# A change to a kernel

A Trainium2 kernel in Tile for eight cores. Each change is traced through the code before it is run; then its result is given, and at the end why.

## The inputs

From the reference program:

~~~python
D_MODEL = 1024
BATCH = 1
SEQ = 512
DEPTH = 1
DIFF_HEADS = 4
DIFF_QK_DIM = 64
DIFF_V_DIM = 2 * DIFF_QK_DIM
DIFF_WIDTH = DIFF_HEADS * DIFF_V_DIM
MOBA_HEADS = 8
MOBA_HEAD_DIM = 64
MOBA_WIDTH = MOBA_HEADS * MOBA_HEAD_DIM
MOBA_BLOCK = 256
MOBA_TOPK = 3
MOBA_Q_CHUNK = 16
MIX_WIDTH = DIFF_WIDTH + MOBA_WIDTH
IN_WIDTH = 4 * DIFF_WIDTH + 4 * MOBA_WIDTH
N_BUCKETS = 32
MAX_DISTANCE = 128
N_BIAS_HEADS = DIFF_HEADS + MOBA_HEADS
Q_BLOCK = 128
NORM_EPS = 1e-6
SUBLN_EPS = 1e-5
NEG = -1e30
kernel_name = "hymba_diff_moba_hybrid"
_drawn_inputs = setup_float32
def setup_float32(seed: int = 0) -> dict:
    key = jax.random.key(0)
    ks = jax.random.split(key, 8)
    x = jax.random.normal(ks[0], (BATCH, SEQ, D_MODEL), jnp.float32)
    norm_pre_g = 1.0 + 0.02 * jax.random.normal(ks[1], (DEPTH, D_MODEL), jnp.float32)
    w_in = jax.random.normal(ks[2], (DEPTH, D_MODEL, IN_WIDTH), jnp.float32) * D_MODEL ** -0.5
    diff_lambda = 0.1 * jax.random.normal(ks[3], (DEPTH, 4, DIFF_QK_DIM), jnp.float32)
    diff_subln_g = 1.0 + 0.02 * jax.random.normal(ks[4], (DEPTH, DIFF_V_DIM), jnp.float32)
    w_out = jax.random.normal(ks[5], (DEPTH, MIX_WIDTH, D_MODEL), jnp.float32) * MIX_WIDTH ** -0.5
    norm_post_g = 1.0 + 0.02 * jax.random.normal(ks[6], (DEPTH, D_MODEL), jnp.float32)
    rel_bias = 0.2 * jax.random.normal(ks[7], (N_BUCKETS, N_BIAS_HEADS), jnp.float32)
    return {"x": x, "norm_pre_g": norm_pre_g, "w_in": w_in, "diff_lambda": diff_lambda,
            "diff_subln_g": diff_subln_g, "w_out": w_out, "norm_post_g": norm_post_g,
            "rel_bias": rel_bias}
def setup_float32(seed=0):
    import zlib
    import numpy as np
    out = dict(_drawn_inputs(seed))
    spreads = {}
    factors = {'diff_lambda': 8.0, 'diff_subln_g': 4.119, 'norm_post_g': 3.88}
    for name, (base, spread) in spreads.items():
        noise = np.random.default_rng([zlib.crc32(name.encode()), seed]).standard_normal(out[name].shape)
        drawn = base * np.exp(spread * noise) if base else spread * noise
        out[name] = __import__('jax').numpy.asarray(drawn.astype(out[name].dtype))
    for name, factor in factors.items():
        out[name] = (out[name] * factor).astype(out[name].dtype)
    return out
def setup_inputs():
    return {k: jnp.asarray(v).astype(jnp.bfloat16) for k, v in setup_float32(0).items()}
~~~

## The kernel

This version passes the check below.

~~~python
import math
import numpy as np
from concourse import bass, mybir
F32 = mybir.dt.float32
BF16 = mybir.dt.bfloat16
ALU = mybir.AluOpType
ACT = mybir.ActivationFunctionType
GROUPS = [list(range(8))]
NEG = -1.0e30
N_BUCKETS, MAX_DISTANCE = 32, 128
def input_shard_spec():
    return {"w_in": (None, None, "core_a")}
def _bucket(n):
    n = np.maximum(n, 0)
    exact = N_BUCKETS // 2
    nf = np.maximum(n, 1).astype(np.float32)
    large = exact + (
        np.log(nf / np.float32(exact), dtype=np.float32)
        / np.float32(math.log(MAX_DISTANCE / exact))
        * np.float32(N_BUCKETS - exact)
    ).astype(np.int32)
    return np.where(n < exact, n, np.minimum(large, N_BUCKETS - 1))
def _bias_table():
    dist = np.arange(255, -128, -1)
    t = np.zeros((33, 383), np.float32)
    ok = dist >= 0
    t[_bucket(dist)[ok], np.nonzero(ok)[0]] += 1.0
    t[31, ok] -= 1.0
    t[32, ~ok] = 1.0
    return t
def _role_table():
    t = np.zeros((8, 27), np.float32)
    for r in range(8):
        diff = r < 4
        t[r, :3] = [-0.5, 1.0, 0.0] if diff else [0.0, 0.0, 1.0]
        for c in range(2):
            t[r, 3 + 12 * c + (r if diff else 2 * r - 4 + c)] = 1.0
    return t
def kernel(tc, ins, outs):
    with (
        tc.sbuf_pool(name="const", bufs=1) as cp,
        tc.sbuf_pool(name="work", bufs=2) as wp,
        tc.psum_pool(name="psA", bufs=4) as psA,
        tc.psum_pool(name="psP", bufs=2) as psP,
        tc.psum_pool(name="psO", bufs=2) as psO,
        tc.manual_schedule(),
    ):
        hT = [cp.tile([128, 2, 4, 8, 32], BF16, name=f"hT{c}") for c in range(2)]
        oT = [cp.tile([128, 8, 32], BF16, name=f"oT{c}") for c in range(2)]
        gat = [cp.tile([128, 8, 256], BF16, name=f"gat{c}") for c in range(2)]
        with tc.collective(
            replica_groups=GROUPS, shared_outs=[t[:] for t in hT + oT + gat], sems=8
        ) as cc:
            _body(tc, ins, outs[0], cp, wp, psA, psP, psO, cc, hT, oT, gat)
def _body(tc, ins, out, cp, wp, psA, psP, psO, cc, hT, oT, gat):
    nc = tc.nc
    x, w_in, w_out = ins["x"], ins["w_in"], ins["w_out"]
    bias_tab = nc.inline_tensor(_bias_table(), name="bias_tab")
    role_tab = nc.inline_tensor(_role_table(), name="role_tab")
    LAM0 = 0.8 - 0.6 * math.exp(0.0)
    AX = mybir.AxisListType.X
    def const(value, name, dtype=F32, shape=(128, 1)):
        t = cp.tile(list(shape), dtype, name=name)
        nc.vector.memset(t[:], value)
        return t
    xt = cp.tile([128, 2, 256], BF16, name="xt")
    w = cp.tile([128, 8, 4, 128], BF16, name="w")
    wo = cp.tile([128, 8, 1024], BF16, name="wo")
    w_view = w_in[0].rearrange("(n p h) (i c) -> p n (h i) c", n=4, h=2, i=4)
    def load_w(eng, col, n):
        eng.dma_start(
            out=w[:, 2 * n : 2 * n + 2].rearrange("p h i c -> p (h i) c"),
            in_=w_view[:, n, :, bass.ds(col, 128)],
        )
    pid_s = nc.sync.partition_id()
    pid_a = nc.scalar.partition_id()
    x_view = x[0].rearrange("(c r) (n f) -> n r c f", c=2, n=4)
    row0 = nc.sync.snap(pid_s * 32)
    for c in range(2):
        nc.sync.dma_start(out=xt[:, c, :], in_=x_view[:, bass.ds(row0, 32), c, :])
    col_a = nc.scalar.snap((pid_a % 4) * 128)
    load_w(nc.scalar, col_a, 0)
    g_pre = cp.tile([128, 8], BF16, name="g_pre")
    nc.sync.dma_start(
        out=g_pre[:].rearrange("p (n h) -> p n h", h=2),
        in_=ins["norm_pre_g"][0].rearrange("(n p h) -> p n h", n=4, h=2),
        allow_slow_non_contiguous=True,
    )
    col_s = nc.sync.snap((pid_s % 4) * 128)
    load_w(nc.sync, col_s, 1)
    role = cp.tile([128, 27], F32, name="role")
    nc.sync.dma_start(out=role[:], in_=role_tab[bass.ds(pid_s, 1), :].broadcast_to([128, 27]))
    relb = cp.tile([32, 12], BF16, name="relb")
    nc.sync.dma_start(out=relb[:], in_=ins["rel_bias"][:, :])
    btab = cp.tile([33, 383], F32, name="btab")
    nc.sync.dma_start(out=btab[:], in_=bias_tab[:])
    load_w(nc.sync, col_s, 2)
    load_w(nc.sync, col_s, 3)
    lamp = cp.tile([128, 4, 64], BF16, name="lamp")
    nc.sync.dma_start(out=lamp[:], in_=ins["diff_lambda"][0:1].broadcast_to([128, 4, 64]))
    subg = cp.tile([128, 1], BF16, name="subg")
    nc.sync.dma_start(
        out=subg[:], in_=ins["diff_subln_g"][0:1, :].rearrange("o p -> p o"),
        allow_slow_non_contiguous=True,
    )
    gpost = cp.tile([128, 256], BF16, name="gpost")
    for n in range(4):
        nc.sync.dma_start(
            out=gpost[32 * n : 32 * n + 32, :],
            in_=ins["norm_post_g"][0:1, 256 * n : 256 * n + 256].broadcast_to([32, 256]),
        )
    ones = const(1.0, "ones", BF16, (128, 128))
    one = const(1.0, "one")
    nc.scalar.preload_act_table_set("natural_log_exp_and_others")
    ident = cp.tile([128, 128], BF16, name="ident")
    nc.gpsimd.affine_select(
        out=ident[:], in_=ones[:], pattern=[[-1, 128]], compare_op=ALU.is_equal,
        fill=0.0, base=0, channel_multiplier=1,
    )
    junkw = const(0.0, "junkw", BF16, (128, 512))
    eps6 = const(1e-6, "eps6")
    eps5 = const(1e-5, "eps5")
    mean = const(1.0 / 128.0, "mean", BF16, (128, 128))
    relb16 = cp.tile([33, 2], BF16, name="relb16")
    nc.vector.memset(relb16[32:33, :], NEG)
    qz = [cp.tile([128, 2, 256], BF16, name=f"qz{c}") for c in range(2)]
    for c in range(2):
        nc.vector.memset(qz[c][64:128, 0, :], 0.0)
        nc.vector.memset(qz[c][0:64, 1, :], 0.0)
    id32 = cp.tile([128, 32], F32, name="id32")
    nc.vector.tensor_reduce(
        out=id32[:], in_=ident[:].rearrange("p (n a) -> p a n", n=4), axis=AX, op=ALU.add
    )
    comb = cp.tile([128, 4, 32], BF16, name="comb")
    nc.vector.tensor_scalar(
        out=comb[:], in0=id32[:].unsqueeze(1).broadcast_to([128, 4, 32]),
        scalar1=1.0 / 1024.0, scalar2=None, op0=ALU.mult,
    )
    comb2 = comb[:].rearrange("p n a -> p (n a)")
    def heat(k):
        for _ in range(k):
            hw = psO.tile([128, 512], F32, name="o")
            nc.tensor.matmul(hw[:], lhsT=ones[:], rhs=junkw[:], start=True, stop=True)
    def power(name, ss, eps, expo):
        t = wp.tile(list(ss.shape), F32, name=name + "_t")
        nc.scalar.activation(t[:], ss, ACT.Ln, bias=eps[:])
        r = wp.tile(list(ss.shape), F32, name=name + "_r")
        nc.scalar.activation(r[:], t[:], ACT.Exp, scale=expo)
        return r
    heat(7)
    ssx = wp.tile([128, 2], BF16, name="ssx")
    junk = wp.tile([128, 2, 256], F32, name="xj")
    with nc.allow_low_precision(reason="partial sums of squares feed a bf16 matmul"):
        nc.scalar.activation(junk[:, 0, :], xt[:, 0, :], ACT.Square, accum_out=ssx[:, 0:1])
        nc.vector.tensor_tensor_reduce(
            out=junk[:, 1, :], in0=xt[:, 1, :], in1=xt[:, 1, :], scale=1.0, scalar=0.0,
            op0=ALU.mult, op1=ALU.add, accum_out=ssx[:, 1:2],
        )
    sx = psA.tile([128, 2], F32, name="bank")
    nc.tensor.matmul(sx[:], lhsT=comb2, rhs=ssx[:], start=True, stop=True)
    heat(1)
    rx = power("rx", sx[:], eps6, -0.5)
    hs = [cp.tile([128, 2, 4, 32], BF16, name=f"hs{c}") for c in range(2)]
    tps = []
    for c in range(2):
        dx = wp.tile([128, 128], BF16, name="dx")
        nc.vector.tensor_scalar(
            out=dx[:], in0=ident[:], scalar1=rx[:, c : c + 1], scalar2=None, op0=ALU.mult
        )
        tp = psP.tile([128, 2, 128], F32, name="pt")
        tps.append(tp)
        for hh in range(2):
            nc.tensor.matmul(
                tp[:, hh, :], lhsT=xt[:, c, hh::2], rhs=dx[:],
                start=(hh == 0), stop=True, skip_group_check=True,
            )
    for c in range(2):
        nc.vector.tensor_tensor(
            out=hs[c][:], in0=tps[c][:].rearrange("p h (n a) -> p h n a", n=4),
            in1=g_pre[:].rearrange("p (n h) -> p h n", h=2).unsqueeze(3).broadcast_to([128, 2, 4, 32]),
            op=ALU.mult,
        )
        dst = hT[c][:].rearrange("p h n r a -> p (h n) r a")
        inc = cc.remote_dma_broadcast_einops(
            dst, hs[c][:].rearrange("p h n a -> p (h n) a"),
            remote_sem=cc.sems[c], repeat="R p f a -> S p f R a",
        )
        cc.wait_inc(cc.sems[c], inc, acquire=[dst])
    pick = wp.tile([32, 2, 12], F32, name="pick")
    nc.vector.tensor_tensor(
        out=pick[:], in0=relb[:].unsqueeze(1).broadcast_to([32, 2, 12]),
        in1=role[0:32, 3:27].rearrange("p (c h) -> p c h", c=2), op=ALU.mult,
    )
    with nc.allow_low_precision(reason="one of the twelve terms is nonzero"):
        nc.vector.tensor_reduce(out=relb16[0:32, :], in_=pick[:], axis=AX, op=ALU.add)
    btab16 = cp.tile([33, 383], BF16, name="btab16")
    nc.scalar.copy(btab16[:], btab[:])
    vp = psA.tile([2, 383], F32, name="bank")
    nc.tensor.matmul(vp[:], lhsT=relb16[:], rhs=btab16[:], start=True, stop=True)
    vec = cp.tile([2, 383], BF16, name="vec")
    nc.scalar.copy(vec[:], vp[:])
    bS = cp.tile([128, 2, 256], BF16, name="bS")
    for c in range(2):
        src = vec[c : c + 1, 127:128]
        nc.scalar.dma_start(
            out=bS[:, c, :], in_=bass.AP(src.tensor, src.offset, [src.ap[0], [-1, 128], [1, 256]])
        )
    heat(7)
    expo, flag, nflag = (role[:, k : k + 1] for k in range(3))
    lprod = cp.tile([128, 2, 64], F32, name="lprod")
    nc.gpsimd.tensor_tensor(out=lprod[:], in0=lamp[:, 0::2, :], in1=lamp[:, 1::2, :], op=ALU.mult)
    lsum = cp.tile([128, 2], F32, name="lsum")
    nc.vector.tensor_reduce(out=lsum[:], in_=lprod[:], axis=AX, op=ALU.add)
    lexp = cp.tile([128, 2], F32, name="lexp")
    nc.scalar.activation(lexp[:], lsum[:], ACT.Exp)
    ml = cp.tile([128, 1], F32, name="ml")
    nc.gpsimd.tensor_tensor(out=ml[:], in0=lexp[:, 1:2], in1=lexp[:, 0:1], op=ALU.subtract)
    nc.gpsimd.tensor_scalar(
        out=ml[:], in0=ml[:], scalar1=-LAM0, scalar2=flag, op0=ALU.add, op1=ALU.mult
    )
    nc.gpsimd.tensor_tensor(out=ml[:], in0=ml[:], in1=nflag, op=ALU.add)
    gscale = cp.tile([128, 1], F32, name="gscale")
    nc.gpsimd.tensor_scalar(
        out=gscale[:], in0=subg[:], scalar1=1.0 - LAM0, scalar2=flag, op0=ALU.mult, op1=ALU.mult
    )
    nc.gpsimd.tensor_tensor(out=gscale[:], in0=gscale[:], in1=nflag, op=ALU.add)
    nc.vector.tensor_copy(wo[0:1, :, 0:1], hT[0][0:1, 0, 0, :, 0:1])
    for t in range(8):
        nc.sync.dma_start(out=wo[:, t], in_=w_out[0, 128 * t : 128 * t + 128, :])
    kT = [cp.tile([128, 256], BF16, name=f"kT{c}") for c in range(2)]
    v1 = [cp.tile([128, 2, 2, 128], BF16, name=f"v1{c}") for c in range(2)]
    gate = [cp.tile([128, 256], F32, name=f"gate{c}") for c in range(2)]
    ogT = [cp.tile([128, 256], BF16, name=f"ogT{c}") for c in range(2)]
    fin = [cp.tile([128, 256], BF16, name=f"fin{c}") for c in range(2)]
    st = {}
    def hrow(c, k):
        return hT[c][:, k % 2, k // 2].rearrange("p r a -> p (r a)")
    def proj_qk(c):
        qk = psA.tile([128, 2, 256], F32, name="bank")
        st["qk", c] = qk
        for k in range(8):
            for sec in (1, 0):
                nc.tensor.matmul(
                    qk[:, sec, :], lhsT=w[:, k, sec, :], rhs=hrow(c, k),
                    start=(k == 0 and sec == 1), stop=(k == 7), skip_group_check=True,
                )
    def keep_qk(c):
        qk = st.pop(("qk", c))
        nc.scalar.copy(kT[c][:], qk[:, 1, :])
        nc.scalar.activation(qz[c][0:64, 0, :], qk[0:64, 0, :], ACT.Copy, scale=0.125)
        nc.vector.tensor_scalar(
            out=qz[c][64:128, 1, :], in0=qk[64:128, 0, :], scalar1=0.125, scalar2=None, op0=ALU.mult
        )
    def proj_v(c):
        vg = psA.tile([128, 2, 256], F32, name="bank")
        st["vg", c] = vg
        for k in range(8):
            for b in range(2):
                nc.tensor.matmul(
                    vg[:, 0, 128 * b : 128 * b + 128],
                    lhsT=hrow(c, k)[:, 128 * b : 128 * b + 128], rhs=w[:, k, 2, :],
                    start=(k == 0 and b == 0), stop=(k == 7), skip_group_check=True,
                )
    def keep_v(c):
        v = st["vg", c][:, 0, :].rearrange("p (b h e) -> p b h e", b=2, h=2)
        for m in range(2):
            nc.scalar.activation(
                v1[c][:, :, m, 64 * m : 64 * m + 64], v[:, :, m, :], ACT.Copy
            )
            nc.scalar.activation(
                v1[c][:, :, m, 64 - 64 * m : 128 - 64 * m], v[:, :, 1 - m, :], ACT.Copy, scale=flag
            )
    def proj_g(c):
        vg = st["vg", c]
        for k in range(8):
            nc.tensor.matmul(
                vg[:, 1, :], lhsT=w[:, k, 3, :], rhs=hrow(c, k),
                start=False, stop=(k == 7), skip_group_check=True,
            )
    def keep_g(c):
        z = st.pop(("vg", c))[:, 1, :]
        e = wp.tile([128, 256], F32, name="ge")
        nc.scalar.activation(e[:], z, ACT.Exp, scale=-1.0)
        l = wp.tile([128, 256], F32, name="gl")
        nc.scalar.activation(l[:], e[:], ACT.Ln, bias=one[:])
        sg = wp.tile([128, 256], F32, name="gs")
        nc.scalar.activation(sg[:], l[:], ACT.Exp, scale=-1.0)
        nc.vector.scalar_tensor_tensor(
            out=gate[c][:], in0=z, scalar=gscale[:, 0:1], in1=sg[:], op0=ALU.mult, op1=ALU.mult
        )
    def scores(i):
        n = 128 * (i + 1)
        ch, b0 = i // 2, 128 * (i % 2)
        if i < 2:
            bank = psA.tile([128, 2, n], F32, name="bank")
            s = [bank[:, c, :] for c in range(2)]
        else:
            bank = None
            s = [psA.tile([128, 512], F32, name="bank")[:, 0:n] for c in range(2)]
        st["s", i] = (bank, s)
        for c in range(2):
            for kc in range(ch + 1):
                m = min(256, n - 256 * kc)
                nc.tensor.matmul(
                    s[c][:, 256 * kc : 256 * kc + m], lhsT=qz[ch][:, c, b0 : b0 + 128],
                    rhs=kT[kc][:, 0:m], start=(kc == 0 and (c == 0 or i > 1)), stop=False,
                    skip_group_check=True,
                )
            m = min(256, n)
            nc.tensor.matmul(
                s[c][:, n - m : n], lhsT=ident[:], rhs=bS[:, c, 256 - m : 256], start=False, stop=True,
                skip_group_check=True,
            )
    def soft(i):
        n = 128 * (i + 1)
        bank, s = st.pop(("s", i))
        nm = wp.tile([128, 2], F32, name="nm")
        sums = wp.tile([128, 2], F32, name="sums")
        p = wp.tile([128, 2, 512], BF16, name="p")
        st["p", i] = (p, sums)
        if bank is not None:
            nc.vector.tensor_reduce(out=nm[:], in_=bank[:], axis=AX, op=ALU.max, negate=True)
        for c in range(2):
            if bank is None:
                nc.vector.tensor_reduce(
                    out=nm[:, c : c + 1], in_=s[c], axis=AX, op=ALU.max, negate=True
                )
            nc.scalar.activation(
                p[:, c, 0:n], s[c], ACT.Exp, bias=nm[:, c : c + 1], accum_out=sums[:, c : c + 1]
            )
    def norm(i):
        p, sums = st.pop(("p", i))
        rec = wp.tile([128, 2], F32, name="rec")
        dg = wp.tile([128, 2, 128], BF16, name="dg")
        st["pd", i] = (p, dg)
        for c in range(2):
            nc.vector.reciprocal(rec[:, c : c + 1], sums[:, c : c + 1])
            nc.vector.tensor_scalar(
                out=dg[:, c, :], in0=ident[:], scalar1=rec[:, c : c + 1],
                scalar2=ml[:, 0:1] if c else 1.0, op0=ALU.mult, op1=ALU.mult,
            )
    def turn(i, engines):
        p, dg = st.pop(("pd", i))
        pts = wp.tile([128, 4, 2, 128], BF16, name="pts")
        st["pts", i] = pts
        for j0, eng in zip(range(0, i + 1, 2), engines):
            j1 = min(j0 + 2, i + 1)
            pt = psP.tile([128, 2, 2, 128], F32, name="pt")
            for c in range(2):
                for j in range(j0, j1):
                    nc.tensor.matmul(
                        pt[:, j - j0, c, :], lhsT=p[:, c, 128 * j : 128 * j + 128], rhs=dg[:, c, :],
                        start=(j == j0 and c == 0), stop=True, skip_group_check=True,
                    )
            if eng == "D":
                nc.vector.tensor_copy(pts[:, j0:j1], pt[:, 0 : j1 - j0])
            else:
                nc.scalar.copy(pts[:, j0:j1], pt[:, 0 : j1 - j0])
    def mix(i):
        pts = st.pop(("pts", i))
        o = psO.tile([128, 512], F32, name="o")
        a = o[:, 0:128]
        for j in range(i + 1):
            for c in range(2):
                nc.tensor.matmul(
                    a, lhsT=v1[j // 2][:, j % 2, c, :], rhs=pts[:, j, c, :],
                    start=(j == 0 and c == 0), stop=(j == i and c == 1),
                )
        sq = wp.tile([128, 128], BF16, name="sq")
        nc.scalar.activation(sq[:], a, ACT.Square)
        st["o", i] = (o, sq)
    def rms(i):
        ch, b0 = i // 2, 128 * (i % 2)
        o, sq = st.pop(("o", i))
        nc.tensor.matmul(o[:, 256:384], lhsT=mean[:], rhs=sq[:], start=True, stop=True)
        rs = power("rs", o[:, 256:384], eps5, expo)
        x1 = wp.tile([128, 128], F32, name="x1")
        nc.vector.tensor_tensor(
            out=x1[:], in0=o[:, 0:128], in1=gate[ch][:, b0 : b0 + 128], op=ALU.mult
        )
        st["r", i] = (x1, rs)
    def gated(i):
        ch, b0 = i // 2, 128 * (i % 2)
        x1, rs = st.pop(("r", i))
        nc.vector.tensor_tensor(
            out=ogT[ch][:, b0 : b0 + 128], in0=x1[:], in1=rs[:], op=ALU.mult
        )
    def swap(ph):
        inc = cc.remote_dma_broadcast_einops(
            oT[ph][:], ogT[ph][:], remote_sem=cc.sems[2 + ph], rearrange="R p (S a) -> S p R a",
        )
        cc.wait_inc(cc.sems[2 + ph], inc, acquire=[oT[ph][:]])
    def project_out(ph):
        y = psO.tile([128, 512], F32, name="o")
        st["y", ph] = y
        for r in range(8):
            for n in range(4):
                nc.tensor.matmul(
                    y[32 * n : 32 * n + 32, 0:256], lhsT=oT[ph][:, r, :],
                    rhs=wo[:, r, 256 * n : 256 * n + 256], start=(r == 0), stop=(r == 7),
                    tile_position=(0, 32 * n),
                )
    def close(ph):
        y = st.pop(("y", ph))
        ysq = wp.tile([128, 256], BF16, name="yj")
        ssy = wp.tile([128, 1], BF16, name="ssy")
        with nc.allow_low_precision(reason="partial sums of squares feed a bf16 matmul"):
            nc.scalar.activation(ysq[:], y[:, 0:256], ACT.Square, accum_out=ssy[:])
        yg = wp.tile([128, 256], F32, name="yg")
        nc.vector.tensor_tensor(out=yg[:], in0=y[:, 0:256], in1=gpost[:], op=ALU.mult)
        nc.tensor.matmul(y[:, 256:257], lhsT=comb2, rhs=ssy[:], start=True, stop=True)
        ry = power("ry", y[:, 256:257], eps6, -0.5)
        o_view = out[0].rearrange("(h r a) c -> h a r c", h=2, r=8)
        for half in range(2):
            part = slice(64 * half, 64 * half + 64)
            sem = cc.sems[4 + 2 * ph + half]
            nc.vector.scalar_tensor_tensor(
                out=fin[ph][part], in0=yg[part], scalar=ry[part, 0:1], in1=xt[part, ph, :],
                op0=ALU.mult, op1=ALU.add,
            )
            inc = cc.remote_dma_broadcast_einops(
                gat[ph][part], fin[ph][part], remote_sem=sem, repeat="R p f -> S p R f"
            )
            cc.wait_inc(sem, inc, acquire=[gat[ph][part]])
            for n in (2 * half, 2 * half + 1):
                nc.sync.dma_start(
                    out=o_view[ph, :, :, 256 * n : 256 * n + 256], in_=gat[ph][32 * n : 32 * n + 32]
                )
    proj_qk(0)
    keep_qk(0)
    proj_v(0)
    keep_v(0)
    scores(0)
    soft(0)
    scores(1)
    soft(1)
    norm(0)
    proj_g(0)
    norm(1)
    proj_qk(1)
    keep_g(0)
    turn(0, "D")
    keep_qk(1)
    turn(1, "D")
    proj_v(1)
    keep_v(1)
    mix(0)
    scores(2)
    soft(2)
    mix(1)
    scores(3)
    rms(0)
    rms(1)
    gated(0)
    gated(1)
    swap(0)
    norm(2)
    soft(3)
    proj_g(1)
    turn(2, "DA")
    keep_g(1)
    norm(3)
    turn(3, "DA")
    mix(2)
    rms(2)
    gated(2)
    mix(3)
    rms(3)
    project_out(0)
    gated(3)
    swap(1)
    close(0)
    project_out(1)
    close(1)
~~~

## The check

Each version is built for the chip and then run in the instruction-level simulator with its race detector on. The run must end, and the outputs must be finite and agree with the reference within bounds. A version can fail by a data race, a semaphore race, a deadlock, NaN or inf, wrong values, a read of memory that it has not written, or a refusal by the build. The simulator fills memory that was never written with NaN and refuses most reads of bytes that still belong to an earlier tile. Tile gives a tile its slot at its first write; tiles of one tag take their slots in the order in which the code first writes them, while other ready work may be reordered; a deadlock over slots is found when the kernel is built. The race detector takes semaphore waits and drains, with what follows from them, as order. Queue order serves between TensorE's matmuls and transposes, except in the row-tile case below; on another engine it does not order a compute instruction's write after an earlier compute instruction's read, whatever the distance. It also counts as data races, when nothing orders them, two engines on one PSUM bank and 32-partition quadrant, reads included; two matmuls from different row tiles of one tiling mode into one bank and quadrant; and two Pool instructions in which different Q7 cores both read or both write the same 16 partitions, the cores being counted from each operand's start partition. A wait on an engine's compute instruction covers its earlier compute instructions. Most reads of SBUF or PSUM bytes last written under another tensor's name are refused, padding included.

## Change 1, to the kernel above

~~~diff
--- before.py
+++ after.py
@@ -76,8 +76,9 @@
     pid_a = nc.scalar.partition_id()
     x_view = x[0].rearrange("(c r) (n f) -> n r c f", c=2, n=4)
     row0 = nc.sync.snap(pid_s * 32)
-    for c in range(2):
-        nc.sync.dma_start(out=xt[:, c, :], in_=x_view[:, bass.ds(row0, 32), c, :])
+    nc.sync.dma_start(out=xt[:, 0, :], in_=x_view[:, bass.ds(row0, 32), 0, :])
+    row_a = nc.scalar.snap(pid_a * 32)
+    nc.scalar.dma_start(out=xt[:, 1, :], in_=x_view[:, bass.ds(row_a, 32), 1, :])
     col_a = nc.scalar.snap((pid_a % 4) * 128)
     load_w(nc.scalar, col_a, 0)
     g_pre = cp.tile([128, 8], BF16, name="g_pre")
@@ -95,7 +96,6 @@
     btab = cp.tile([33, 383], F32, name="btab")
     nc.sync.dma_start(out=btab[:], in_=bias_tab[:])
     load_w(nc.sync, col_s, 2)
-    load_w(nc.sync, col_s, 3)
     lamp = cp.tile([128, 4, 64], BF16, name="lamp")
     nc.sync.dma_start(out=lamp[:], in_=ins["diff_lambda"][0:1].broadcast_to([128, 4, 64]))
     subg = cp.tile([128, 1], BF16, name="subg")
@@ -186,6 +186,8 @@
             remote_sem=cc.sems[c], repeat="R p f a -> S p f R a",
         )
         cc.wait_inc(cc.sems[c], inc, acquire=[dst])
+    nc.vector.tensor_copy(w[0:1, 6:8, 0, 0:1], hs[0][0:1, :, 0, 0:1])
+    load_w(nc.sync, col_s, 3)
     pick = wp.tile([32, 2, 12], F32, name="pick")
     nc.vector.tensor_tensor(
         out=pick[:], in0=relb[:].unsqueeze(1).broadcast_to([32, 2, 12]),
@@ -235,10 +237,11 @@
     st = {}
     def hrow(c, k):
         return hT[c][:, k % 2, k // 2].rearrange("p r a -> p (r a)")
-    def proj_qk(c):
-        qk = psA.tile([128, 2, 256], F32, name="bank")
-        st["qk", c] = qk
-        for k in range(8):
+    def proj_qk(c, ks=range(8)):
+        if 0 in ks:
+            st["qk", c] = psA.tile([128, 2, 256], F32, name="bank")
+        qk = st["qk", c]
+        for k in ks:
             for sec in (1, 0):
                 nc.tensor.matmul(
                     qk[:, sec, :], lhsT=w[:, k, sec, :], rhs=hrow(c, k),
@@ -251,10 +254,11 @@
         nc.vector.tensor_scalar(
             out=qz[c][64:128, 1, :], in0=qk[64:128, 0, :], scalar1=0.125, scalar2=None, op0=ALU.mult
         )
-    def proj_v(c):
-        vg = psA.tile([128, 2, 256], F32, name="bank")
-        st["vg", c] = vg
-        for k in range(8):
+    def proj_v(c, ks=range(8)):
+        if 0 in ks:
+            st["vg", c] = psA.tile([128, 2, 256], F32, name="bank")
+        vg = st["vg", c]
+        for k in ks:
             for b in range(2):
                 nc.tensor.matmul(
                     vg[:, 0, 128 * b : 128 * b + 128],
@@ -263,16 +267,15 @@
                 )
     def keep_v(c):
         v = st["vg", c][:, 0, :].rearrange("p (b h e) -> p b h e", b=2, h=2)
-        for m in range(2):
-            nc.scalar.activation(
-                v1[c][:, :, m, 64 * m : 64 * m + 64], v[:, :, m, :], ACT.Copy
-            )
-            nc.scalar.activation(
-                v1[c][:, :, m, 64 - 64 * m : 128 - 64 * m], v[:, :, 1 - m, :], ACT.Copy, scale=flag
-            )
-    def proj_g(c):
+        nc.scalar.activation(v1[c][:, :, 0, 0:64], v[:, :, 0, :], ACT.Copy)
+        nc.scalar.activation(v1[c][:, :, 0, 64:128], v[:, :, 1, :], ACT.Copy, scale=flag)
+        nc.vector.tensor_scalar(
+            out=v1[c][:, :, 1, 0:64], in0=v[:, :, 0, :], scalar1=flag, scalar2=None, op0=ALU.mult
+        )
+        nc.vector.tensor_copy(v1[c][:, :, 1, 64:128], v[:, :, 1, :])
+    def proj_g(c, ks=range(8)):
         vg = st["vg", c]
-        for k in range(8):
+        for k in ks:
             nc.tensor.matmul(
                 vg[:, 1, :], lhsT=w[:, k, 3, :], rhs=hrow(c, k),
                 start=False, stop=(k == 7), skip_group_check=True,
@@ -285,6 +288,9 @@
         nc.scalar.activation(l[:], e[:], ACT.Ln, bias=one[:])
         sg = wp.tile([128, 256], F32, name="gs")
         nc.scalar.activation(sg[:], l[:], ACT.Exp, scale=-1.0)
+        st["zg", c] = (z, sg)
+    def gates(c):
+        z, sg = st.pop(("zg", c))
         nc.vector.scalar_tensor_tensor(
             out=gate[c][:], in0=z, scalar=gscale[:, 0:1], in1=sg[:], op0=ALU.mult, op1=ALU.mult
         )
@@ -411,13 +417,12 @@
         nc.tensor.matmul(y[:, 256:257], lhsT=comb2, rhs=ssy[:], start=True, stop=True)
         ry = power("ry", y[:, 256:257], eps6, -0.5)
         o_view = out[0].rearrange("(h r a) c -> h a r c", h=2, r=8)
+        nc.vector.scalar_tensor_tensor(
+            out=fin[ph][:], in0=yg[:], scalar=ry[:, 0:1], in1=xt[:, ph, :], op0=ALU.mult, op1=ALU.add
+        )
         for half in range(2):
             part = slice(64 * half, 64 * half + 64)
             sem = cc.sems[4 + 2 * ph + half]
-            nc.vector.scalar_tensor_tensor(
-                out=fin[ph][part], in0=yg[part], scalar=ry[part, 0:1], in1=xt[part, ph, :],
-                op0=ALU.mult, op1=ALU.add,
-            )
             inc = cc.remote_dma_broadcast_einops(
                 gat[ph][part], fin[ph][part], remote_sem=sem, repeat="R p f -> S p R f"
             )
@@ -426,49 +431,55 @@
                 nc.sync.dma_start(
                     out=o_view[ph, :, :, 256 * n : 256 * n + 256], in_=gat[ph][32 * n : 32 * n + 32]
                 )
-    proj_qk(0)
+    early, late = range(6), range(6, 8)
+    proj_qk(0, early)
+    proj_v(0, early)
+    proj_g(0, early)
+    proj_qk(0, late)
     keep_qk(0)
-    proj_v(0)
+    proj_v(0, late)
+    proj_g(0, late)
     keep_v(0)
     scores(0)
     soft(0)
     scores(1)
     soft(1)
+    proj_qk(1)
     norm(0)
-    proj_g(0)
     norm(1)
-    proj_qk(1)
+    turn(0, "D")
+    turn(1, "D")
     keep_g(0)
-    turn(0, "D")
     keep_qk(1)
-    turn(1, "D")
     proj_v(1)
     keep_v(1)
-    mix(0)
     scores(2)
     soft(2)
+    mix(0)
     mix(1)
+    gates(0)
     scores(3)
     rms(0)
     rms(1)
+    norm(2)
     gated(0)
     gated(1)
     swap(0)
-    norm(2)
     soft(3)
     proj_g(1)
     turn(2, "DA")
+    mix(2)
     keep_g(1)
     norm(3)
+    project_out(0)
     turn(3, "DA")
-    mix(2)
+    gates(1)
+    mix(3)
     rms(2)
+    close(0)
+    rms(3)
     gated(2)
-    mix(3)
-    rms(3)
-    project_out(0)
     gated(3)
     swap(1)
-    close(0)
     project_out(1)
     close(1)
~~~

### Trace

1. The hunks, in order.
 - The two `xt` loads split over the sync and scalar queues, with new register `row_a`.
 - `load_w(nc.sync, col_s, 3)` (w rows k=6,7) moves below the `hT` broadcasts, behind a one-partition `tensor_copy` into `w[0:1, 6:8, 0, 0:1]`.
 - `proj_qk`, `proj_v` and `proj_g` take a range `ks`, and tiles are made when 0 is in it (tag "bank", psA, 4 slots).
 - `keep_v` moves two of its four copies to VectorE.
 - `keep_g` splits; the final product is now `gates`, so the vg bank and `gs` live longer.
 - `close` forms `fin[ph]` in one instruction for 128 partitions.
 - The main order changes, touching tags "bank", "pt" and "o" and the work tags.

2. Split `xt` load. Sync writes `xt[:, 0, :]` and scalar writes `xt[:, 1, :]`, which are disjoint bytes. `row_a = pid_a * 32` is snapped on the issuing engine, and the slice `bass.ds(row_a, 32), 1` is the former c=1 slice. Each transfer is [128,256] as before. The `Square` reads half 0, `tensor_tensor_reduce` reads half 1, and the `xt[:, c, hh::2]` matmuls follow; each read has its DMA as the writer.

3. Late w load. The copy's output `w[0:1, 6:8, 0, 0:1]` has shape [1,2,1], and `hs[0][0:1, :, 0, 0:1]` is [1,2,1]. Both are BF16 in SBUF from partition 0. The DMA then overwrites those two elements, a write after a write that Tile orders. Does anything read w k=6,7 earlier in the code? The first reader is `proj_qk(0, late)`, far below. `load_w` with n=3 fills `w[:, 6:8]` completely. `hs[0]` is only read, beside a broadcast that also reads it.

4. Projection split and accumulation bits. For qk: k=0, sec=1 has `start` true and clears the bank; k=0, sec=0 finds clear bits and overwrites; k=1..5 add. The late call with k=6,7 takes `st["qk", c]` and adds, with `stop` at 7. For vg: `proj_v` k=0, b=0 clears the bank, b=1 overwrites, and `proj_g(0, early)` with `start=False` finds columns 256..511 clear at k=0. No later `start` hits that bank, since the late ks are 6 and 7. The PSUM page of the Trainium skill allows exactly this: `first_mm` only on the first matmul issued there, groups on disjoint columns. Chunk 1 uses the default ranges in the same order, and `proj_g(1)` still follows `proj_v(1)`.

5. `keep_v`. Old m=0 wrote 0:64 from head 0 and 64:128 from head 1 times flag. Old m=1 wrote 64:128 from head 1 and 0:64 from head 0 times flag. The four new instructions write the same. VectorE reads one PSUM tensor plus the pointer scalar `flag` ([128,1], F32), which is legal. ScalarE and VectorE now both read the vg bank. Is that a bank conflict? Tile's bank tracker serializes two engines on one bank within a tensor, and both go through the same tile.

6. `gates` and `close`. `z` and `sg` pass through `st["zg", c]`; `gate[0]` is written before `rms(0)` and `gate[1]` before `rms(2)`. `gs` has two slots for two chunks. In `close`, `fin[ph][:]` takes yg, ry and xt, all starting at partition 0. Both broadcasts then read their half, and semaphores 4..7 are unchanged in index and use.

7. Tag "bank". Order: sx, vp, qk0, vg0, s0, s1, qk1, vg1, s2a, s2b, s3a, s3b. s0 and s1 need sx and vp, both read long before. qk1 needs qk0, freed by `keep_qk(0)`. vg1 needs s0 or s1, freed by `soft`. At s2a and s2b the holders are vg0 and vg1 while qk1 and the scores are free: four in all. At s3 vg0 is freed by `gates(0)` and s2 by `soft(2)`. With slots taken in strict rotation vg1 would wait for vg0, but the passing version's s3b would equally land on the vg1 slot before `keep_g(1)`. The allocator draws from a free pool, so this closes.

8. Tag "o", two slots. `mix(0)` and `mix(1)` hold both, and `rms(0)`, `rms(1)` free them. `mix(2)` takes one and `project_out(0)` the other. Then `mix(3)` needs a third while o2 awaits `rms(2)` and y0 awaits `close(0)`, both written after `mix(3)`. Is this a deadlock? In strict written order on TensorE it would be: the `mix(3)` matmul would wait for o2's release, which needs the `mean` matmul of `rms(2)` queued behind it.
 Under the stated rule only the first writes of one tag keep written order, and other ready work may be reordered. `rms(2)` first-writes no "o" tile; it writes into o2. Its inputs are `sq` from `mix(2)` and `gate[1]` from `gates(1)`, both independent of `mix(3)`. Its tags rs_t, rs_r and x1 have slots free after `gated(0)` and `gated(1)`. So it can go ahead and release o2, and `mix(3)` follows. What `tc.manual_schedule()` does to that freedom is not printed, so some risk stays.

9. Remaining tags. "pt": each of `turn`'s tiles is copied out at once. p: soft(2) after turn(0) and turn(1), and soft(3) makes two live. dg: norm(3) follows turn(2). pts: turn(2) follows `mix(0)` and `mix(1)`. sq: `mix(3)` makes two live at most. x1 and rs: `rms(2)` and `rms(3)` make two.

10. Cross-core order. `swap(0)` precedes `project_out(0)`, `close(0)` precedes `swap(1)`, and every core runs the same sequence. No core's send of oT[0] depends on a peer's later step. Row positions `tile_position=(0, 32 * n)` are column tiles, unchanged.

11. Weighing. The arithmetic and shapes hold. The riskiest place is the first write of `mix(3)`'s "o" tile with o2 and y0 both live. It closes because `rms(2)`'s `nc.tensor.matmul(o[:, 256:384], lhsT=mean[:], ...)` is ready work that needs no new "o" slot. If written order is binding under `manual_schedule`, the build would find a slot deadlock instead. The forecast is a pass, with that doubt.

Verdict before the run: it passes the check (chance of passing: 60 in 100).

### Result

The version deadlocked.

~~~text
concourse.bass_interp.DeadlockException: Deadlock detected!
Tile o_576 (needed by I-577, InstMatmult from kernel.py::371) is waiting for a slot of tag 'o' (without tag= or offset=, a tile's tag is its name) of pool 'psO' (bufs=2); all of that tag's slots are held by o_508, o_529.
If the tiles on a line above must be live at the same time, raise bufs= for their tag or give some of them another tag.
Core 0, ins I-578, InstMatmult from kernel.py::371 deadlocked waiting for instruction I-577, InstMatmult from kernel.py::371 to start in instruction I-578
Core 0, ins I-579, InstMatmult from kernel.py::371 deadlocked waiting for instruction I-578, InstMatmult from kernel.py::371 to start in instruction I-579
Core 0, ins I-586, InstActivation from kernel.py::376 deadlocked waiting for instruction I-584, InstMatmult from kernel.py::371 to complete in instruction I-586
Core 0, ins I-587, InstMatmult from kernel.py::381 deadlocked waiting for instruction I-584, InstMatmult from kernel.py::371 to start in instruction I-587
Core 0, ins I-589, InstActivation from kernel.py::146 deadlocked waiting for instruction I-587, InstMatmult from kernels/t
~~~

## Trying a fix

Step 8 found this: o_576 is the tile of `mix(3)`, whose eight matmuls are I-577 to I-584; o_508 is that of `mix(2)`, o_529 the `y` of `project_out(0)`. I-587 is the `mean` matmul of `rms(2)`, held behind them. Writing `rms(2)` first frees o_508.

~~~diff
--- before.py
+++ after.py
@@ -475,6 +475,6 @@
     turn(3, "DA")
     gates(1)
+    rms(2)
     mix(3)
-    rms(2)
     close(0)
     rms(3)
~~~

With `rms(2)` first, every reader of the `mix(2)` tile is written before `mix(3)` asks for a slot, and `gates(1)` still precedes `rms(2)`. Live "o" tiles stay at two; `project_out(1)` takes a slot freed by `close(0)` or `rms(3)`. `sq`, `x1`, `rs_t` and `rs_r` keep at most two live. The remaining risk is a race or wrong value that the deadlock hid; none shows in a recount. Chance of passing: 88 in 100.

The patched version passed the check.

The run confirms the order: with `rms(2)` ahead of `mix(3)`, the check passes; the patched version was not run on a chip. The patch cures the fault for the check. It gives up one part of the change's order, the `mix(3)` matmuls ahead of the `mean` matmul of `rms(2)`. By the slot count, `close(0)` written before `mix(3)` would also free a slot; no run tested that.

## Why change 1 failed

The deciding rule is that two slots serve two live tiles, and an instruction that waits for a slot must not hold back the release of every slot of its tag. Here both releases stood behind `mix(3)` on TensorE: that of o_508 needs the `mean` matmul of `rms(2)`, and that of o_529 needs the `comb2` matmul of `close(0)`, which writes into the same tile. The slot count comes from `bufs=2` of `psO`; that TensorE keeps the written order here comes from the message, with `tc.manual_schedule()` the likely reason. The kernel before the change wrote `rms(2)` before `mix(3)`, and `rms(3)` before `project_out(0)`.

On a chip. The build stops while the instructions are being ordered, so no program exists and nothing reaches a chip.

The trace in hindsight. Step 8 found the right tiles, two slots and third claimant, and even stated the deadlock under strict TensorE order. It then let `rms(2)` go ahead of `mix(3)` because "other ready work may be reordered". That freedom was assumed to apply inside `tc.manual_schedule()`, whose line is printed in `kernel`. The step noted the doubt, yet step 11 ranked it below a pass.

Step 7 weighed strict rotation of the "bank" slots and left it to the free pool. Rotation is excluded by the kernel before the change: `s3b` would then need `vg1`'s slot, which `keep_g(1)` releases only after `proj_g(1)`, written after `scores(3)`. The patched version passed with all the other hunks in place, so no second fault was hidden behind the first for this check.

To carry over. When calls are reordered under `tc.manual_schedule()`, list for each pool tag the tiles live at each first write. Where all slots are held, check that at least one of them can be freed without any instruction that is held behind the waiting one, by its engine's order or through a dependence on another engine.
